# A change to a kernel

A Trainium2 kernel in Tile for eight cores. Each change is traced through the code before it is run; then its result is given, and at the end why.

## The inputs

From the reference program:

~~~python
D_MODEL = 2048
BATCH = 1
SEQ = 256
DEPTH = 1
N_MEM = 256
CONV_WIDTH = D_MODEL // 2
CONV_K = 3
HG_HEADS = 8
HG_KEY_DIM = 128
HG_VAL_DIM = D_MODEL // 2 // HG_HEADS
HG_FWIDTH = HG_HEADS * HG_KEY_DIM
HG_VWIDTH = HG_HEADS * HG_VAL_DIM
HG_CHUNK = 64
LOG_TINY = 1e-30
MEM_HEADS = 4
MEM_HEAD_DIM = D_MODEL // 2 // MEM_HEADS
MEM_WIDTH = MEM_HEADS * MEM_HEAD_DIM
BRANCH_WIDTH = D_MODEL // 2
N_BRANCH = 3
FFN_DIM = 256 * (-(-8 * D_MODEL // (3 * 256)))
RMS_EPS = 1e-6
IN_SPLITS = [CONV_WIDTH, CONV_WIDTH, CONV_WIDTH,
             HG_FWIDTH, HG_FWIDTH, HG_VWIDTH, HG_VWIDTH,
             MEM_WIDTH,
             D_MODEL, D_MODEL, D_MODEL]
N_IN = sum(IN_SPLITS)
kernel_name = 'hybrid_conv_hgrn2_memxattn_block'
_drawn_inputs = setup_float32
def setup_float32(seed: int = 0) -> dict:
    key = jax.random.key(0)
    ks = jax.random.split(key, 20)
    def nrm(k, shape, scale):
        return jax.random.normal(k, shape, jnp.float32) * scale
    def gain(k):
        return 1.0 + nrm(k, (DEPTH, D_MODEL), 0.02)
    return {
        'x': nrm(ks[0], (BATCH, SEQ, D_MODEL), 1.0),
        'mem': nrm(ks[1], (BATCH, N_MEM, D_MODEL), 1.0),
        'w_in': nrm(ks[2], (DEPTH, D_MODEL, N_IN), D_MODEL ** -0.5),
        'conv_mix_w': nrm(ks[3], (DEPTH, CONV_K, CONV_WIDTH), CONV_K ** -0.5),
        'hg_lower_bounds': nrm(ks[4], (DEPTH, HG_FWIDTH), 0.1),
        'hg_norm_w': 1.0 + nrm(ks[5], (DEPTH, HG_VWIDTH), 0.02),
        'w_mem_kv': nrm(ks[6], (DEPTH, D_MODEL, 2 * MEM_WIDTH), D_MODEL ** -0.5),
        'w_branch': nrm(ks[7], (DEPTH, N_BRANCH, BRANCH_WIDTH, D_MODEL), BRANCH_WIDTH ** -0.5),
        'w_out': nrm(ks[8], (DEPTH, D_MODEL, D_MODEL), D_MODEL ** -0.5),
        'norm_mix_pre': gain(ks[9]),
        'norm_mix_post': gain(ks[10]),
        'norm_mem': gain(ks[11]),
        'norm_ffn_pre': gain(ks[12]),
        'norm_ffn_post': gain(ks[13]),
        'w_ffn_up': nrm(ks[14], (DEPTH, D_MODEL, 2 * FFN_DIM), D_MODEL ** -0.5),
        'conv_ffn_w': nrm(ks[15], (DEPTH, CONV_K, FFN_DIM), CONV_K ** -0.5),
        'conv_ffn_b': nrm(ks[16], (DEPTH, FFN_DIM), 0.01),
        'w_ffn_down': nrm(ks[17], (DEPTH, FFN_DIM, D_MODEL), FFN_DIM ** -0.5),
    }
def setup_float32(seed=0):
    import zlib
    import numpy as np
    out = dict(_drawn_inputs(seed))
    spreads = {}
    factors = {'hg_norm_w': 27.154,
     'norm_mix_post': 3.478,
     'norm_mem': 8.0,
     'norm_ffn_pre': 3.504,
     'norm_ffn_post': 16.631,
     'conv_ffn_b': 24.296}
    for name, (base, spread) in spreads.items():
        noise = np.random.default_rng([zlib.crc32(name.encode()), seed]).standard_normal(out[name].shape)
        drawn = base * np.exp(spread * noise) if base else spread * noise
        out[name] = __import__('jax').numpy.asarray(drawn.astype(out[name].dtype))
    for name, factor in factors.items():
        out[name] = (out[name] * factor).astype(out[name].dtype)
    return out
def setup_inputs():
    return {k: jnp.asarray(v).astype(jnp.bfloat16) for k, v in setup_float32(0).items()}
~~~

## The kernel

This version passes the check below. Lines that stand in the diff are not repeated here, as marked.

~~~python
# ... lines 1 to 6 stand in the diff
ACTF = mybir.ActivationFunctionType
ALU = mybir.AluOpType
AX = mybir.AxisListType
ALL = ("core_a", "core_b", "hbm")
GROUPS = [list(range(8))]
EPS = 1e-6
TINY = 1e-30
LN2 = 0.6931471805599453
def input_shard_spec():
    return {
        "conv_mix_w": (None, None, ALL),
        "hg_lower_bounds": (None, ALL),
        "hg_norm_w": (None, ALL),
        "w_branch": (None, None, None, ALL),
        "w_out": (None, ALL, None),
        "conv_ffn_w": (None, None, ALL),
        "conv_ffn_b": (None, ALL),
        "w_ffn_down": (None, ALL, None),
    }
def _consts():
    import ml_dtypes
    p = np.arange(128)
    ident = np.eye(128, dtype=np.float32)
    ones = np.full((128, 128), 1.0 / 128, np.float32)
    cb = np.concatenate([ident, ones], 1).astype(ml_dtypes.bfloat16)
    blk = (p[:, None] // 8 == p[None, :] // 8).astype(np.float32) / 2048.0
    j, i = p[:, None], p[None, :]
    masks = []
    for w in (64, 32, 16, 8, 4, 2):
        m = (j // (2 * w) == i // (2 * w)) & (j % (2 * w) < w) & (i % (2 * w) >= w)
        masks.append(m)
    masks.append((j // 2 == i // 2) & (j <= i))
    mk = np.stack(masks, 1).astype(np.uint8)
    mk = np.repeat(mk[:, :, None, :], 2, axis=2)
    return cb, blk.astype(np.float32), np.ascontiguousarray(mk.reshape(128, 7 * 256))
def kernel(tc, ins, outs):
    nc = tc.nc
    V, S, PE, GP, SP = nc.vector, nc.scalar, nc.tensor, nc.gpsimd, nc.sync
    out = outs[0]
    cb_np, blk_np, mk_np = _consts()
    d_cb = nc.inline_tensor(cb_np, name="c_idones")
    d_blk = nc.inline_tensor(blk_np, name="c_blk")
# ... lines 49 to 54 stand in the diff
    w_br = ins["w_branch"][0]
    w_out = ins["w_out"][0]
    w_dn = ins["w_ffn_down"][0]
# ... lines 58 to 64 stand in the diff
        pp = st.enter_context(tc.psum_pool(name="pp", bufs=8))
        st.enter_context(tc.manual_schedule(engines={mybir.EngineType.PE, mybir.EngineType.Activation}))
# ... lines 67 to 121 stand in the diff
                         in_=ins["x"][0, bass.ds(pid * 16 + 128 * t, 16), :].rearrange("t (g c) -> (t g) c", g=8))
        wBr = []
        for b in range(3):
            t = chunk("wBr%d" % b) if b != 1 else wBr[0]
            o = 8 if b == 1 else 0
            load(t[:, o:o + 8, :], w_br[b].rearrange("(k p) n -> p k n", p=128))
            wBr.append(t)
        wO = chunk("wO")
        wOv = wO[:].rearrange("p a b -> p (a b)").rearrange("p (k n) -> p k n", k=2)
        for k in range(2):
            load(wOv[:, k, :], w_out[128 * k:128 * (k + 1), :])
        upr = w_up.rearrange("(k p) n -> p k n", p=128)
        def up_load(dst, c0, n):
            for h in range(2):
                load(dst[:, 8 * h:8 * h + 8, :], upr[:, 8 * h:8 * h + 8, bass.ds(pid * 704 + c0, n)])
        wU0, wU1, wU2, wU3 = [chunk("wU%d" % i) for i in range(4)]
        wU4 = cp.tile([128, 16, 384], BF, name="wU4")
        up_load(wU2[:, :, 0:192], 512, 192)
        load(wU2[:, :, 192:256], upr[:, :, bass.ds(pid * 704 + 5632 + 640, 64)])
        up_load(wU0, 0, 256)
        up_load(wU3, 5632, 256)
        up_load(wU1, 256, 256)
        up_load(wU4, 5632 + 256, 384)
        wUt = []
        for t_ in (wU0, wU1, wU2, wU3):
            wUt += [t_[:, :, 0:128], t_[:, :, 128:256]]
        wUt += [wU4[:, :, 128 * i:128 * i + 128] for i in range(3)]
        wD = []
        for c in range(3):
            t = chunk("wD%d" % c)
            tv = t[:].rearrange("p a b -> p (a b)").rearrange("p (k n) -> p k n", k=2)
            for k in range(2):
                r0 = 256 * c + 128 * k
# ... lines 155 to 192 stand in the diff
            for k in range(8):
                kk = 8 * h + k
                PE.transpose(pt[:, k, :], src[:, t, 128 * kk:128 * (kk + 1)], ident)
            if eng is V:
                V.tensor_tensor(dst[:, 8 * h:8 * h + 8, 128 * t:128 * (t + 1)], pt[:],
                                gain[:, 8 * h:8 * h + 8].unsqueeze(2).to_broadcast([128, 8, 128]), ALU.mult)
            else:
                for k in range(8):
                    kk = 8 * h + k
# ... lines 202 to 248 stand in the diff
        V.tensor_copy(par[:], pst[:])
        lb = cp.tile([128, 8], F32, name="lb")
        V.tensor_tensor(lb[:, 0:1], par[:, 35:36], par[:, 35:36], ALU.subtract)
        S.activation(lb[:, 1:2], lb[:, 0:1], ACTF.Exp)
        V.reciprocal(lb[:, 2:3], lb[:, 1:2])
        V.tensor_tensor(lb[:, 3:4], lb[:, 1:2], lb[:, 2:3], ALU.mult)
        V.tensor_tensor(lb[:, 4:5], lb[:, 3:4], lb[:, 3:4], ALU.subtract)
        V.tensor_scalar(lb[:, 4:5], lb[:, 4:5], 0.0, 1.0, ALU.max, ALU.min)
# ... lines 257 to 305 stand in the diff
            nb = 128 // w
            bv = bt[:].rearrange("p (n h w) -> p n h w", h=2, w=w)
            xv = X[:, l, :].rearrange("p (n h w) -> p n h w", h=2, w=w)
            ref = bv[:, :, 0, w - 1:w].to_broadcast([128, nb, w])
            V.tensor_tensor(xv[:, :, 0, :], ref, bv[:, :, 0, :], ALU.subtract)
            V.tensor_tensor(xv[:, :, 1, :], bv[:, :, 1, :], ref, ALU.subtract)
        V.tensor_scalar(X[:, 6, 0:128], bt[:, 0:128], -1.0, bt[:, 127:128], ALU.mult, ALU.add)
# ... lines 313 to 321 stand in the diff
            xv, gv = vw(X[:, l, :]), vw(G[:, l, :])
            V.tensor_tensor(gv[:, :, 0, :], xv[:, :, 0, :], vw(kt[:])[:, :, 0, :], ALU.mult)
            V.tensor_tensor(gv[:, :, 1, :], xv[:, :, 1, :], vw(qt[:])[:, :, 1, :], ALU.mult)
# ... lines 325 to 339 stand in the diff
                if l == 7:
                    PE.matmul(pg[:, 1, 0, :], lhsT=G[:, 6, 0:128], rhs=G[:, 6, 128:256], start=True, stop=True)
                    continue
                for c in range(2):
                    s = slice(128 * c, 128 * c + 128)
                    if l < 6:
                        PE.matmul(pg[:, l - l0, c, :], lhsT=G[:, l, s], rhs=G[:, l, s], start=True, stop=True)
                    else:
                        PE.matmul(pg[:, 0, c, :], lhsT=qb[:, 1, s], rhs=qb[:, 0, s], start=True, stop=True)
            for l in (l0, l0 + 1):
                if l == 7:
# ... lines 351 to 400 stand in the diff
            for c in range(2):
                PE.matmul(psc[:], lhsT=qT[:, c, 128 * t:128 * t + 128], rhs=kT[:, c, :], start=(c == 0), stop=(c == 1))
            mx = t2.tile([128, 1], F32, name="mx")
            V.reduce_max(mx[:], psc[:], axis=AX.X)
            V.tensor_scalar(mx[:], mx[:], -1.0 / 16, None, ALU.mult)
            pe_ = t2.tile([128, 256], F32, name="pe_", tag="f1", bufs=5)
            sm = t2.tile([128, 1], F32, name="sm")
            S.activation(pe_[:], psc[:], ACTF.Exp, bias=mx[:], scale=1.0 / 16, accum_out=sm[:])
            V.reciprocal(sm[:], sm[:])
# ... lines 410 to 448 stand in the diff
            m = t2.tile([128, 256], F32, name="rsm", tag="f1", bufs=5)
            V.tensor_tensor(m[:], a[:, 0, :], a[:, 1, :], ALU.add)
            return m
        def rstd_a(v):
            sq = t2.tile([128, 256], BF, name="sqj", tag="hb", bufs=3)
            ss = t2.tile([128, 1], F32, name="ssq")
            S.activation(sq[:], v, ACTF.Square, accum_out=ss[:])
            return ss
        def rstd_b(ss):
            pr = ps([128, 1])
            PE.matmul(pr[:], lhsT=blk[:], rhs=ss[:], start=True, stop=True)
            r = t2.tile([128, 1], F32, name="rsd")
            V.tensor_scalar(r[:], pr[:], EPS, None, ALU.add)
# ... lines 462 to 468 stand in the diff
            for b in (1, 0, 2):
                for k in range(8):
                    w = wBr[b][:, (8 if b == 1 else 0) + k, 128 * c:128 * c + 128]
                    PE.matmul(pb_[:, b, :], lhsT=w, rhs=yr[b][:, k, ts], start=(k == 0), stop=(k == 7))
            pr = t2.tile([128, 3, 128], F32, name="mpr")
            V.scalar_tensor_tensor(pr[:], gt[:, c, :, ts], 1.0, pb_[:], ALU.add, ALU.mult)
            V.tensor_tensor(pr[:, 0, :], pr[:, 0, :], pr[:, 1, :], ALU.add)
            V.tensor_tensor(mg[:, c, :], pr[:, 0, :], pr[:, 2, :], ALU.add)
        def mix_out(mg):
            part = big([128, 2048], BF, "part")
            for n in range(4):
                po_ = ps([128, 512])
                for c in range(2):
                    PE.matmul(po_[:], lhsT=mg[:, c, :], rhs=wOv[:, c, 512 * n:512 * n + 512], start=(c == 0), stop=(c == 1))
                if n % 2 == 0:
                    S.mul(part[:, 512 * n:512 * n + 512], po_[:], 0.5)
                else:
# ... lines 486 to 492 stand in the diff
            V.scalar_tensor_tensor(m[:], m[:], r[:], gains["norm_mix_post"][:], ALU.mult, ALU.mult)
            V.tensor_tensor(x1[:, t, :], m[:], xres[:, t, :], ALU.add)
            ss2 = rstd_a(x1[:, t, :])
            yield
            r2 = rstd_b(ss2)
            h2 = t2.tile([128, 256], BF, name="h2", tag="hb", bufs=3)
            V.scalar_tensor_tensor(h2[:], x1[:, t, :], r2[:], gains["norm_ffn_pre"][:], ALU.mult, ALU.mult)
            yield
            pt = ps([128, 2, 128], BF)
            for c in range(2):
                PE.transpose(pt[:, c, :], h2[:, 128 * c:128 * c + 128], ident)
# ... lines 504 to 514 stand in the diff
        merge_c(0, 1, mg0)
        psf = ps([128, 64], BF)
        PE.transpose(psf[:], stf[:], ident[0:64, 0:64])
        fpar = cp.tile([128, 64], F32, name="fpar")
# ... lines 519 to 537 stand in the diff
            for k in range(16):
# ... lines 539 to 544 stand in the diff
            for i_, c in enumerate((5, 0, 1, 2, 3, 4)):
                n = 64 if c == 5 else 128
                p = up_tile(t, c)
# ... lines 548 to 558 stand in the diff
                    V.tensor_tensor(act[0:64, t, 5, :], p[64:128, :], ge[0:64, :], ALU.mult)
                else:
                    pv = up_tile(t, 6 + c)
                    between(2 * i_ + 1)
                    V.tensor_tensor(act[:, t, c, :], pv[:], ge[:], ALU.mult)
        def down_half(t):
            part = big([128, 2048], BF, "part")
            for n in range(4):
                pd = ps([128, 512])
                for i, c in enumerate((5, 0, 1, 2, 3, 4)):
                    q = 64 if c == 5 else 128
                    PE.matmul(pd[:], lhsT=act[0:q, t, c, :], rhs=wD[c][0:q, 512 * n:512 * n + 512],
                              start=(i == 0), stop=(i == 5))
                if n % 2 == 0:
                    S.copy(part[:, 512 * n:512 * n + 512], pd[:])
                else:
# ... lines 575 to 597 stand in the diff
~~~

## The check

Each version is built for the chip and then run in the instruction-level simulator with its race detector on. The run must end, and the outputs must be finite and agree with the reference within bounds. A version can fail by a data race, a semaphore race, a deadlock, NaN or inf, wrong values, a read of memory that it has not written, or a refusal by the build. The simulator fills memory that was never written with NaN and refuses most reads of bytes that still belong to an earlier tile. Tile gives a tile its slot at its first write; tiles of one tag take their slots in the order in which the code first writes them, while other ready work may be reordered; a deadlock over slots is found when the kernel is built. The race detector takes semaphore waits and drains, with what follows from them, as order. Queue order serves between TensorE's matmuls and transposes, except in the row-tile case below; on another engine it does not order a compute instruction's write after an earlier compute instruction's read, whatever the distance. It also counts as data races, when nothing orders them, two engines on one PSUM bank and 32-partition quadrant, reads included; two matmuls from different row tiles of one tiling mode into one bank and quadrant; and two Pool instructions in which different Q7 cores both read or both write the same 16 partitions, the cores being counted from each operand's start partition. A wait on an engine's compute instruction covers its earlier compute instructions. Most reads of SBUF or PSUM bytes last written under another tensor's name are refused, padding included.

## Change 1, to the kernel above

~~~diff
--- before.py
+++ after.py
@@ -1,6 +1,7 @@
 import numpy as np
 import concourse.bass as bass
 from concourse import mybir
+from concourse.libnrt import CoreAddress, get_dma_mask_from_physical
 F32 = mybir.dt.float32
 BF = mybir.dt.bfloat16
 U8 = mybir.dt.uint8
@@ -49,6 +50,7 @@
     d_mk = nc.inline_tensor(mk_np, name="c_masks")
     pid = SP.snap(SP.partition_id())
     hd = SP.snap(pid // 2)
+    par2 = SP.snap(pid % 2)
     w_in = ins["w_in"][0]
     w_mkv = ins["w_mem_kv"][0]
     w_up = ins["w_ffn_up"][0]
@@ -58,7 +60,7 @@
     import contextlib
     with contextlib.ExitStack() as st:
         cp = st.enter_context(tc.sbuf_pool(name="cp", bufs=1))
-        wp = st.enter_context(tc.sbuf_pool(name="wp", bufs=8))
+        wp = st.enter_context(tc.sbuf_pool(name="wp", bufs=7))
         xp = st.enter_context(tc.sbuf_pool(name="xp", bufs=2))
         tp = st.enter_context(tc.sbuf_pool(name="tp", bufs=1))
         t2 = st.enter_context(tc.sbuf_pool(name="t2", bufs=2))
@@ -67,55 +69,83 @@
         def ps(shape, dt=F32):
             return pp.tile(shape, dt, name="ps", tag="ps")
         def big(shape, dt, nm):
-            return tp.tile(shape, dt, name=nm, tag="rr", bufs=4)
+            return tp.tile(shape, dt, name=nm, tag="rr", bufs=3)
+        idones = cp.tile([128, 256], BF, name="idones")
+        S.dma_start(out=idones[:], in_=d_cb[:, :])
+        ident, ones = idones[:, 0:128], idones[:, 128:256]
+        stgA = cp.tile([16, 128], BF, name="stgA")
+        S.dma_start(out=stgA[:], in_=ins["norm_mix_pre"][0].rearrange("(k p) -> k p", p=128))
+        S.preload_act_table_set("natural_log_exp_and_others")
+        masks = cp.tile([128, 7, 2, 128], U8, name="masks")
+        stg = cp.tile([64, 128], BF, name="stg")
+        stf = cp.tile([64, 128], BF, name="stf")
+        fo = tp.tile([128, 2, 256], F32, name="fo")
+        sc = tp.tile([128, 2, 128], BF, name="sc")
+        u = tp.tile([128, 258], F32, name="u")
+        gb = cp.tile([128, 6, 258], F32, name="gb")
+        GP.memset(stg[:], 0.0)
+        GP.dma_start(out=stg[35:36, :], in_=ins["hg_lower_bounds"][:, :])
+        GP.dma_start(out=stg[16:32, :], in_=ins["norm_mem"][0].rearrange("(k p) -> k p", p=128))
+        GP.dma_start(out=stg[32:35, :], in_=ins["conv_mix_w"][0])
+        GP.dma_start(out=stg[36:37, :], in_=ins["hg_norm_w"][:, :])
+        GP.memset(stf[:], 0.0)
+        GP.memset(fo[:], 1.0)
+        GP.memset(sc[:], 0.0)
+        GP.memset(u[:, 0:2], 0.0)
+        GP.memset(gb[:, :, 0:2], 0.0)
+        def cvec(val, nm):
+            t = cp.tile([128, 1], F32, name=nm)
+            V.memset(t[:], val)
+            return t
+        epst, two50, ln50, mhalf = cvec(EPS, "epst"), cvec(2.0 ** -50, "two50"), cvec(-50.0 * LN2, "ln50"), cvec(-0.5, "mhalf")
+        zero = cvec(0.0, "zero")
+        onesf = cp.tile([128, 128], F32, name="onesf")
+        V.memset(onesf[:], 1.0)
         bulk = []
-        def load(dst, src, free=False):
+        def load(dst, src):
             i = SP.dma_start(out=dst, in_=src)
-            if not free and len(bulk) >= 16:
+            if len(bulk) >= 3:
                 tc.add_manual_dep(i.ins, bulk[-3].ins.name,
                                   mybir.DependencyInfo(mybir.DependencyClass.Sync, mybir.DependencyReason.DATA),
                                   reason="few bulk loads in flight")
             bulk.append(i)
         def chunk(name):
             return wp.tile([128, 16, 256], BF, name=name, tag="w")
-        def seg(dst, src, split=1):
-            r = src.rearrange("(k p) n -> p k n", p=128)
-            n = 16 // split
-            for h in range(split):
-                load(dst[:, n * h:n * h + n, :], r[:, n * h:n * h + n, :])
-        S.preload_act_table_set("natural_log_exp_and_others")
+        def cols(name, src, off):
+            t = chunk(name)
+            r = src[:, bass.ds(off, 256)].rearrange("(k p) n -> p k n", p=128)
+            for h in range(2):
+                load(t[:, 8 * h:8 * h + 8, :], r[:, 8 * h:8 * h + 8, :])
+            return t
         xin = xp.tile([128, 2, 2048], BF, name="xin", tag="x8")
         load(xin[:, 0, :], ins["x"][0, 0:128, :])
         load(xin[:, 1, :], ins["x"][0, 128:256, :])
-        stgA = cp.tile([16, 128], BF, name="stgA")
-        S.dma_start(out=stgA[:], in_=ins["norm_mix_pre"][0].rearrange("(k p) -> k p", p=128))
-        idones = cp.tile([128, 256], BF, name="idones")
-        S.dma_start(out=idones[:], in_=d_cb[:, :])
-        ident, ones = idones[:, 0:128], idones[:, 128:256]
-        wA = chunk("wA")
-        seg(wA[:, :, 0:128], w_in[:, bass.ds(pid * 128 + 4096, 128)])
-        seg(wA[:, :, 128:256], w_in[:, bass.ds(pid * 128 + 3072, 128)])
-        wB = chunk("wB")
-        seg(wB[:, :, 0:128], w_in[:, bass.ds(pid * 128 + 5120, 128)])
+        wP1 = cols("wP1", w_in, hd * 256 + par2 * 1024 + 4096)
+        wP2 = cols("wP2", w_in, hd * 256 + par2 * 3072 + 3072)
         mem = xp.tile([128, 2, 2048], BF, name="mem", tag="x8")
         load(mem[:, 0, :], ins["mem"][0, 0:128, :])
         load(mem[:, 1, :], ins["mem"][0, 128:256, :])
-        seg(wB[:, :, 128:256], w_in[:, bass.ds(pid * 128 + 6144, 128)])
-        wK = chunk("wK")
-        seg(wK, w_mkv[:, bass.ds(hd * 256, 256)], 2)
-        wV = chunk("wV")
-        seg(wV[:, :, 0:128], w_mkv[:, bass.ds(pid * 128 + 1024, 128)])
-        seg(wV[:, :, 128:256], w_in[:, bass.ds(pid * 128 + 1024, 128)])
-        wC = chunk("wC")
-        seg(wC[:, :, 0:128], w_in[:, bass.ds(pid * 128 + 2048, 128)])
-        wQ = chunk("wQ")
-        seg(wQ, w_in[:, bass.ds(hd * 256 + 7168, 256)], 2)
-        seg(wC[:, :, 128:256], w_in[:, bass.ds(pid * 128, 128)])
-        wG = []
-        for b in range(3):
-            g = chunk("wG%d" % b)
-            seg(g, w_in[:, bass.ds(pid * 256 + 8192 + 2048 * b, 256)], 2)
-            wG.append(g)
+        SP.dma_start(out=masks[:].rearrange("p a b c -> p (a b c)"), in_=d_mk[:, :])
+        wP3 = cols("wP3", w_mkv, hd * 256 + par2 * 1024)
+        wP4 = cols("wP4", w_in, (1 - par2) * 7168 + hd * 256)
+        wP5 = cols("wP5", w_in, hd * 256 + par2 * 1024 + 1024)
+        wG = [cols("wG0", w_in, pid * 256 + 8192)]
+        blk = cp.tile([128, 128], F32, name="blk")
+        SP.dma_start(out=blk[:], in_=d_blk[:, :])
+        for i in range(3):
+            SP.dma_start(out=stf[5 * i:5 * i + 5, :],
+                         in_=ins["conv_ffn_w"][0][i, 0:640].rearrange("(k p) -> k p", p=128))
+        wG.append(cols("wG1", w_in, pid * 256 + 8192 + 2048))
+        SP.dma_start(out=stf[15:18, 0:64], in_=ins["conv_ffn_w"][0][:, 640:704])
+        SP.dma_start(out=stf[18:23, :], in_=ins["conv_ffn_b"][0, 0:640].rearrange("(k p) -> k p", p=128))
+        SP.dma_start(out=stf[23:24, 0:64], in_=ins["conv_ffn_b"][0:1, 640:704])
+        wG.append(cols("wG2", w_in, pid * 256 + 8192 + 4096))
+        gains = {}
+        for name in ("norm_mix_post", "norm_ffn_pre", "norm_ffn_post"):
+            t = cp.tile([128, 256], BF, name="r_" + name)
+            src = ins[name][0:1, :].rearrange("o (g c) -> o g c", g=8).to_broadcast([16, 8, 256])
+            SP.dma_start(out=t[:], in_=src)
+            gains[name] = t
         xres = cp.tile([128, 2, 256], BF, name="xres")
         for t in range(2):
             SP.dma_start(out=xres[:, t, :],
@@ -155,38 +185,28 @@
                 n = min(128, 704 - r0)
                 load(tv[0:n, k, :], w_dn[r0:r0 + n, :])
                 wD.append(tv[:, k, :])
-        stg = cp.tile([64, 128], BF, name="stg")
-        GP.memset(stg[:], 0.0)
-        GP.dma_start(out=stg[35:36, :], in_=ins["hg_lower_bounds"][:, :])
-        GP.dma_start(out=stg[16:32, :], in_=ins["norm_mem"][0].rearrange("(k p) -> k p", p=128))
-        GP.dma_start(out=stg[32:35, :], in_=ins["conv_mix_w"][0])
-        GP.dma_start(out=stg[36:37, :], in_=ins["hg_norm_w"][:, :])
-        stf = cp.tile([64, 128], BF, name="stf")
-        GP.memset(stf[:], 0.0)
-        masks = cp.tile([128, 7, 2, 128], U8, name="masks")
-        GP.dma_start(out=masks[:].rearrange("p a b c -> p (a b c)"), in_=d_mk[:, :])
-        for i in range(3):
-            GP.dma_start(out=stf[6 * i:6 * i + 5, :],
-                         in_=ins["conv_ffn_w"][0][i, 0:640].rearrange("(k p) -> k p", p=128))
-            GP.dma_start(out=stf[6 * i + 5:6 * i + 6, 0:64], in_=ins["conv_ffn_w"][0][i:i + 1, 640:704])
-        GP.dma_start(out=stf[18:23, :], in_=ins["conv_ffn_b"][0, 0:640].rearrange("(k p) -> k p", p=128))
-        GP.dma_start(out=stf[23:24, 0:64], in_=ins["conv_ffn_b"][0:1, 640:704])
-        blk = cp.tile([128, 128], F32, name="blk")
-        GP.dma_start(out=blk[:], in_=d_blk[:, :])
-        gains = {}
-        for name in ("norm_mix_post", "norm_ffn_pre", "norm_ffn_post"):
-            t = cp.tile([128, 256], BF, name="r_" + name)
-            src = ins[name][0:1, :].rearrange("o (g c) -> o g c", g=8).to_broadcast([16, 8, 256])
-            GP.dma_start(out=t[:], in_=src)
-            gains[name] = t
-        def cvec(val, nm):
-            t = cp.tile([128, 1], F32, name=nm)
-            V.memset(t[:], val)
-            return t
-        epst, two50, ln50, mhalf = cvec(EPS, "epst"), cvec(2.0 ** -50, "two50"), cvec(-50.0 * LN2, "ln50"), cvec(-0.5, "mhalf")
-        zero = cvec(0.0, "zero")
-        onesf = cp.tile([128, 128], F32, name="onesf")
-        V.memset(onesf[:], 1.0)
+        rF = cp.tile([128, 256], F32, name="rF")
+        rI = cp.tile([128, 256], F32, name="rI")
+        rQ, rG, rV, rCB, rCC, rCV = [cp.tile([128, 256], BF, name="r" + n) for n in ("Q", "G", "V", "CB", "CC", "CV")]
+        kT = cp.tile([128, 2, 256], BF, name="kT")
+        qT = cp.tile([128, 2, 256], BF, name="qT")
+        yr = [cp.tile([128, 8, 256], BF, name="yr%d" % b) for b in range(3)]
+        mixr = [cp.tile([128, 8, 256], BF, name="mixr%d" % t) for t in range(2)]
+        h2r = [cp.tile([128, 8, 16, 16], BF, name="h2r%d" % t) for t in range(2)]
+        hold = tc.collective(replica_groups=GROUPS, sems=12, shared_outs=[
+            t[:] for t in [rF, rI, rQ, rG, rV, rCB, rCC, rCV, kT, qT] + yr + mixr + h2r])
+        cc = hold.__enter__()
+        def pair_send(slot, sends, arrive):
+            sem = cc.sems[slot]
+            for arm in tc.SwitchCoreId([mybir.EngineType.Pool], n=128):
+                phys = arm.pa.phys
+                for dst, src, j in sends(phys % 2):
+                    to = CoreAddress.from_physical(phys - phys % 2 + j)
+                    cc.remote_dma(dst, src, remote_sem=sem, pid=to.pnc, routing_id=to.rid,
+                                  dma_engine_mask=get_dma_mask_from_physical(phys, phys - phys % 2 + j))
+            cc.wait_inc(sem, 32, acquire=[t for t in arrive])
+        def halves(e, even, odd):
+            return lambda par: [((odd if par else even)[:], e[:, j, :], j) for j in range(2)]
         junk = big([128, 2048], BF, "junk")
         def trans(src, dst, gain, h, t, eng):
             pt = ps([128, 8, 128], BF)
@@ -202,47 +222,52 @@
                     S.activation(dst[:, kk, 128 * t:128 * (t + 1)], pt[:, k, :], ACTF.Copy, scale=gain[:, kk:kk + 1])
         def sumsq(src, ss, t):
             S.activation(junk[:], src[:, t, :], ACTF.Square, accum_out=ss[:, t:t + 1])
-        def inv_rms(ss, nm):
+        def inv_rms_a(ss, nm):
             rt = cp.tile([128, 2], F32, name=nm + "r")
             S.activation(rt[:], ss[:], ACTF.Ln, bias=epst[:], scale=1.0 / 2048)
             S.activation(rt[:], rt[:], ACTF.Exp, scale=-0.5)
             dg = tp.tile([128, 2, 128], F32, name=nm + "dg", tag="dg")
             for t in range(2):
                 V.tensor_scalar(dg[:, t, :], ident, rt[:, t:t + 1], None, ALU.mult)
+            return dg
+        def inv_rms_b(dg, nm):
             pr = ps([128, 256])
             PE.matmul(pr[:], lhsT=onesf[:], rhs=dg[:].rearrange("p a b -> p (a b)"), start=True, stop=True)
             R = cp.tile([128, 256], F32, name=nm + "R")
             S.copy(R[:], pr[:])
-            return rt, R
+            return R
         pstA = ps([128, 16], BF)
         PE.transpose(pstA[:], stgA[:], ident[0:16, 0:16])
         gx = cp.tile([128, 16], F32, name="gx")
         V.tensor_copy(gx[:], pstA[:])
         hT = cp.tile([128, 16, 256], BF, name="hT")
         ssx = cp.tile([128, 2], F32, name="ssx")
+        sumsq(xin, ssx, 0)
+        sumsq(xin, ssx, 1)
         trans(xin, hT, gx, 0, 0, V)
-        sumsq(xin, ssx, 0)
         trans(xin, hT, gx, 0, 1, V)
-        trans(xin, hT, gx, 1, 0, V)
-        trans(xin, hT, gx, 1, 1, S)
-        sumsq(xin, ssx, 1)
-        def proj(w, c0, rhs, tok=None):
-            n = 256 if tok is None else 128
-            sl = slice(0, 256) if tok is None else slice(128 * tok, 128 * tok + 128)
-            p = ps([128, n])
+        trans(xin, hT, gx, 1, 0, S)
+        trans(xin, hT, gx, 1, 1, V)
+        def proj(w, c0, rhs, out=None):
+            p = ps([128, 256]) if out is None else out
             for k in range(16):
-                PE.matmul(p[:], lhsT=w[:, k, c0:c0 + 128], rhs=rhs[:, k, sl], start=(k == 0), stop=(k == 15))
+                PE.matmul(p[:] if out is None else p, lhsT=w[:, k, c0:c0 + 128], rhs=rhs[:, k, :],
+                          start=(k == 0), stop=(k == 15))
             return p
-        def proj_tok(w, c0, lhs, dst, r):
-            p = ps([128, 2, 128])
-            for t in range(2):
-                for k in range(16):
-                    PE.matmul(p[:, t, :], lhsT=lhs[:, k, 128 * t:128 * (t + 1)], rhs=w[:, k, c0:c0 + 128],
-                              start=(k == 0), stop=(k == 15))
-            for t in range(2):
-                S.activation(dst[:, t, :], p[:, t, :], ACTF.Copy, scale=r[:, t:t + 1])
-        p_f = proj(wA, 0, hT)
-        rx, Rx = inv_rms(ssx, "x")
+        def proj2(w, rhs):
+            p = ps([128, 2, 256])
+            for c in range(2):
+                proj(w, 128 * c, rhs, p[:, c, :])
+            return p
+        def scaled(p, R, dt):
+            e = t2.tile([128, 2, 256], dt, name="e%d" % (dt == F32), bufs=1 if dt == F32 else 2)
+            V.tensor_tensor(e[:], p[:], R[:].unsqueeze(1).to_broadcast([128, 2, 256]), ALU.mult)
+            return e
+        dgx = inv_rms_a(ssx, "x")
+        p1 = proj2(wP1, hT)
+        Rx = inv_rms_b(dgx, "x")
+        e1 = scaled(p1, Rx, F32)
+        pair_send(0, halves(e1, rF, rI), [rF[:], rI[:]])
         pst = ps([128, 64], BF)
         PE.transpose(pst[:], stg[:], ident[0:64, 0:64])
         par = cp.tile([128, 64], F32, name="par")
@@ -257,49 +282,43 @@
         V.tensor_scalar(lb[:, 5:6], lb[:, 4:5], TINY, None, ALU.add)
         V.tensor_scalar(lb[:, 6:7], lb[:, 4:5], -1.0, 1.0, ALU.mult, ALU.add)
         V.tensor_tensor(lb[:, 7:8], lb[:, 5:6], lb[:, 6:7], ALU.add)
+        p2 = proj2(wP2, hT)
+        e2 = scaled(p2, Rx, BF)
+        pair_send(1, halves(e2, rQ, rG), [rQ[:], rG[:]])
         def t1(nm, shape=(128, 256), dt=F32):
             return tp.tile(list(shape), dt, name=nm)
         ef, Lf, l2, sg, kt, lf, bt = [t1(n) for n in ("ef", "Lf", "l2", "sg", "kt", "lf", "bt")]
-        V.tensor_tensor(ef[:], p_f[:], Rx[:], ALU.mult)
-        V.tensor_scalar(ef[:], ef[:], -75.0, None, ALU.max)
+        V.tensor_scalar(ef[:], rF[:], -75.0, None, ALU.max)
         S.activation(ef[:], ef[:], ACTF.Exp, scale=-1.0)
         S.activation(Lf[:], ef[:], ACTF.Ln, bias=two50[:], scale=2.0 ** -50)
         S.activation(l2[:], ef[:], ACTF.Ln, bias=lb[:, 7:8], scale=lb[:, 5:6])
         S.activation(sg[:], Lf[:], ACTF.Exp, bias=ln50[:], scale=-1.0)
+        mT = xp.tile([128, 16, 256], BF, name="mT", tag="x8")
+        ssm = cp.tile([128, 2], F32, name="ssm")
+        gm = par[:, 16:32]
+        trans(mem, mT, gm, 0, 0, S)
+        trans(mem, mT, gm, 0, 1, V)
+        sumsq(mem, ssm, 0)
+        trans(mem, mT, gm, 1, 0, V)
+        sumsq(mem, ssm, 1)
+        trans(mem, mT, gm, 1, 1, V)
+        dgm = inv_rms_a(ssm, "m")
         V.scalar_tensor_tensor(lf[:], l2[:], -50.0 * LN2, Lf[:], ALU.add, ALU.subtract)
         for c in range(2):
             s = slice(128 * c, 128 * c + 128)
             V.tensor_tensor_scan(bt[:, s], lf[:, s], zero[:].to_broadcast([128, 128]), 0.0, ALU.add, ALU.add)
         V.scalar_tensor_tensor(kt[:], ef[:], lb[:, 6:7], sg[:], ALU.mult, ALU.mult)
-        fo = t1("fo", (128, 2, 256))
-        GP.memset(fo[:], 1.0)
         odd = lf[:].rearrange("p (n h) -> p n h", h=2)[:, :, 1]
         fov = fo[:].rearrange("p a (n h) -> p a n h", h=2)
         S.activation(fov[:, 0, :, 1], odd, ACTF.Exp)
         S.activation(fov[:, 1, :, 1], odd, ACTF.Exp, scale=-1.0)
-        def silu(p, dst, scale):
-            z = t2.tile([128, 256], F32, name="z", tag="f1", bufs=5)
+        def silu(z, dst, scale):
             zc = t2.tile([128, 256], F32, name="zc", tag="f1", bufs=5)
-            V.tensor_tensor(z[:], p[:], Rx[:], ALU.mult)
-            V.tensor_scalar(zc[:], z[:], -40.0, None, ALU.max)
+            V.tensor_scalar(zc[:], z, -40.0, None, ALU.max)
             S.activation(zc[:], zc[:], ACTF.Exp, scale=-1.0)
             S.activation(zc[:], zc[:], ACTF.Ln, bias=1.0)
             S.activation(zc[:], zc[:], ACTF.Exp, scale=-1.0)
-            V.scalar_tensor_tensor(dst, z[:], scale, zc[:], ALU.mult, ALU.mult)
-        p_q = proj(wA, 128, hT)
-        qt = t1("qt")
-        silu(p_q, qt[:], 128.0 ** -0.5)
-        vt = t1("vt", (128, 2, 128), BF)
-        proj_tok(wB, 0, hT, vt[:], rx)
-        mT = xp.tile([128, 16, 256], BF, name="mT", tag="x8")
-        ssm = cp.tile([128, 2], F32, name="ssm")
-        gm = par[:, 16:32]
-        trans(mem, mT, gm, 0, 0, V)
-        trans(mem, mT, gm, 0, 1, S)
-        trans(mem, mT, gm, 1, 0, V)
-        trans(mem, mT, gm, 1, 1, S)
-        sumsq(mem, ssm, 0)
-        sumsq(mem, ssm, 1)
+            V.scalar_tensor_tensor(dst, z, scale, zc[:], ALU.mult, ALU.mult)
         X = t1("X", (128, 7, 256))
         G = t1("G", (128, 7, 256), BF)
         for l, w in enumerate((64, 32, 16, 8, 4, 2)):
@@ -313,9 +332,14 @@
         V.tensor_copy(X[:, 6, 128:256], bt[:, 128:256])
         S.activation(X[:, 0:4, :], X[:, 0:4, :], ACTF.Exp)
         S.activation(X[:, 4:7, :], X[:, 4:7, :], ACTF.Exp)
-        p_g = proj(wB, 128, hT)
-        sgg = t1("sgg")
-        silu(p_g, sgg[:], 1.0)
+        qt = t1("qt")
+        silu(rQ[:], qt[:], 128.0 ** -0.5)
+        p3 = proj2(wP3, mT)
+        Rm = inv_rms_b(dgm, "m")
+        e3 = scaled(p3, Rm, BF)
+        pair_send(2, lambda p: [(rV[:], e3[:, j, :], j) if p else
+                                (kT[:].rearrange("p a b -> p (a b)"), e3[:].rearrange("p a b -> p (a b)"), j)
+                                for j in range(2)], [kT[:], rV[:]])
         for l, w in enumerate((64, 32, 16, 8, 4, 2, 128)):
             def vw(t):
                 return t.rearrange("p (n h w) -> p n h w", h=2, w=w)
@@ -325,15 +349,24 @@
         qb = t1("qb", (128, 2, 256), BF)
         V.tensor_tensor(qb[:, 0, :], qt[:], fo[:, 0, :], ALU.mult)
         V.tensor_tensor(qb[:, 1, :], kt[:], fo[:, 1, :], ALU.mult)
-        sc = t1("sc", (128, 2, 128), BF)
-        GP.memset(sc[:], 0.0)
         sct = t1("sct", (128, 128), BF)
-        kT = t1("kT", (128, 2, 256), BF)
-        qT = t1("qT", (128, 2, 256), BF)
-        pk = [proj(wK, 128 * c, mT) for c in range(2)]
-        rm, Rm = inv_rms(ssm, "m")
-        for c in range(2):
-            V.tensor_tensor(kT[:, c, :], pk[c][:], Rm[:], ALU.mult)
+        sgg = t1("sgg")
+        silu(rG[:], sgg[:], 1.0)
+        rIb = t1("rIb", dt=BF)
+        V.tensor_copy(rIb[:], rI[:])
+        p4 = proj2(wP4, hT)
+        e4 = scaled(p4, Rx, BF)
+        pair_send(3, lambda p: [(rCB[:], e4[:, j, :], j) if p else
+                                (qT[:].rearrange("p a b -> p (a b)"), e4[:].rearrange("p a b -> p (a b)"), j)
+                                for j in range(2)], [qT[:], rCB[:]])
+        vt = t1("vt", (128, 2, 128), BF)
+        mv = t1("mv", (128, 2, 128), BF)
+        def tok_major(src, dst):
+            p = ps([128, 2, 128], BF)
+            for t in range(2):
+                PE.transpose(p[:, t, :], src[:, 128 * t:128 * t + 128], ident)
+            S.copy(dst[:], p[:])
+        tok_major(rIb, vt)
         for l0 in range(0, 8, 2):
             pg = ps([128, 2, 2, 128])
             for l in (l0, l0 + 1):
@@ -351,50 +384,26 @@
                     S.copy(sct[:], pg[:, 1, 0, :])
                 else:
                     V.copy_predicated(sc[:], masks[:, l, :, :], pg[:, l - l0, :, :])
-        mv = t1("mv", (128, 2, 128), BF)
-        proj_tok(wV, 0, mT, mv[:], rm)
-        p_cc = proj(wV, 128, hT)
-        ccs = t1("ccs")
-        V.tensor_tensor(ccs[:], p_cc[:], Rx[:], ALU.mult)
-        V.tensor_tensor(ccs[:], ccs[:], Rx[:], ALU.mult)
+        p5 = proj2(wP5, hT)
+        e5 = scaled(p5, Rx, BF)
+        pair_send(4, halves(e5, rCC, rCV), [rCC[:], rCV[:]])
         po = ps([128, 256])
         PE.matmul(po[:, 0:128], lhsT=vt[:, 0, :], rhs=sc[:, 0, :], start=True, stop=True)
         PE.matmul(po[:, 128:256], lhsT=vt[:, 0, :], rhs=sct[:], start=True, stop=False)
         PE.matmul(po[:, 128:256], lhsT=vt[:, 1, :], rhs=sc[:, 1, :], start=False, stop=True)
         osq = t1("osq", dt=BF)
         S.activation(osq[:], po[:], ACTF.Square)
-        p_cv = proj(wC, 0, hT)
-        pn = ps([128, 256])
-        PE.matmul(pn[:], lhsT=ones, rhs=osq[:], start=True, stop=True)
-        ro = t1("ro")
-        S.activation(ro[:], pn[:], ACTF.Ln, bias=epst[:])
-        S.activation(ro[:], ro[:], ACTF.Exp, scale=-0.5)
-        V.tensor_tensor(ro[:], ro[:], sgg[:], ALU.mult)
-        yb = t1("yb", dt=BF)
-        V.scalar_tensor_tensor(yb[:], po[:], par[:, 36:37], ro[:], ALU.mult, ALU.mult)
-        yr = [cp.tile([128, 8, 256], BF, name="yr%d" % b) for b in range(3)]
-        ycc = tc.collective(replica_groups=GROUPS, shared_outs=[t[:] for t in yr], sems=3)
-        cc = ycc.__enter__()
-        def gather_y(i, b, src):
-            n = cc.remote_dma_broadcast_einops(yr[b][:], src[:], remote_sem=cc.sems[i], repeat="R p f -> S p R f")
-            cc.wait_inc(cc.sems[i], n, acquire=[yr[b][:]])
-        gather_y(0, 1, yb)
-        u = t1("u", (128, 258))
-        GP.memset(u[:, 0:2], 0.0)
-        V.tensor_tensor(u[:, 2:258], p_cv[:], ccs[:], ALU.mult)
-        cv = t1("cv")
-        V.tensor_scalar(cv[:], u[:, 0:256], par[:, 32:33], None, ALU.mult)
-        V.scalar_tensor_tensor(cv[:], u[:, 1:257], par[:, 33:34], cv[:], ALU.mult, ALU.add)
-        V.scalar_tensor_tensor(cv[:], u[:, 2:258], par[:, 34:35], cv[:], ALU.mult, ALU.add)
-        V.tensor_tensor(cv[:], cv[:], Rx[:], ALU.mult)
-        for c in range(2):
-            p = proj(wQ, 128 * c, hT)
-            V.tensor_tensor(qT[:, c, :], p[:], Rx[:], ALU.mult)
-        p_cb = proj(wC, 128, hT)
-        ya = t1("ya", dt=BF)
-        V.tensor_tensor(ya[:], p_cb[:], cv[:], ALU.mult)
-        gather_y(1, 0, ya)
-        pT = t1("pT", (128, 2, 256), BF)
+        gt = cp.tile([128, 2, 3, 256], BF, name="gt")
+        zgs = []
+        def gate(b, c):
+            p = proj(wG[b], 128 * c, hT)
+            zg = t2.tile([128, 256], F32, name="zg", tag="f1", bufs=5)
+            V.tensor_tensor(zg[:], p[:], Rx[:], ALU.mult)
+            zgs.append((zg, b, c))
+        def gate_tanh():
+            for zg, b, c in zgs:
+                S.activation(gt[:, c, b, :], zg[:], ACTF.Tanh, scale=0.5)
+            zgs.clear()
         pbs = []
         for t in range(2):
             psc = ps([128, 256])
@@ -410,39 +419,53 @@
             pb = t2.tile([128, 256], BF, name="pb", tag="hb", bufs=3)
             V.tensor_scalar(pb[:], pe_[:], sm[:], None, ALU.mult)
             pbs.append(pb)
+        pn = ps([128, 256])
+        PE.matmul(pn[:], lhsT=ones, rhs=osq[:], start=True, stop=True)
+        ro = t1("ro")
+        S.activation(ro[:], pn[:], ACTF.Ln, bias=epst[:])
+        S.activation(ro[:], ro[:], ACTF.Exp, scale=-0.5)
         S.preload_act_table_set("gelu_apprx_tanh_and_others")
-        gt = cp.tile([128, 2, 3, 256], BF, name="gt")
-        def gate(b, c, tok):
-            sl = slice(0, 256) if tok is None else slice(128 * tok, 128 * tok + 128)
-            p = proj(wG[b], 128 * c, hT, tok)
-            zg = t2.tile([128, 256], F32, name="zg", tag="f1", bufs=5)
-            V.tensor_tensor(zg[:, sl], p[:], Rx[:, sl], ALU.mult)
-            S.activation(gt[:, c, b, sl], zg[:, sl], ACTF.Tanh, scale=0.5)
-        gate(0, 0, 0)
-        gate(0, 1, 0)
+        V.tensor_tensor(ro[:], ro[:], sgg[:], ALU.mult)
+        yb = t1("yb", dt=BF)
+        V.scalar_tensor_tensor(yb[:], po[:], par[:, 36:37], ro[:], ALU.mult, ALU.mult)
+        def gather_y(b, src):
+            sem = cc.sems[5 + b]
+            n = cc.remote_dma_broadcast_einops(yr[b][:], src[:], remote_sem=sem, repeat="R p f -> S p R f")
+            cc.wait_inc(sem, n, acquire=[yr[b][:]])
+        gather_y(1, yb)
+        V.tensor_tensor(u[:, 2:258], rCV[:], rCC[:], ALU.mult)
+        cv = t1("cv")
+        V.tensor_scalar(cv[:], u[:, 0:256], par[:, 32:33], None, ALU.mult)
+        V.scalar_tensor_tensor(cv[:], u[:, 1:257], par[:, 33:34], cv[:], ALU.mult, ALU.add)
+        V.scalar_tensor_tensor(cv[:], u[:, 2:258], par[:, 34:35], cv[:], ALU.mult, ALU.add)
+        ya = t1("ya", dt=BF)
+        V.tensor_tensor(ya[:], rCB[:], cv[:], ALU.mult)
+        gather_y(0, ya)
+        gate(0, 0)
+        tok_major(rV, mv)
+        pT = t1("pT", (128, 2, 256), BF)
         ptp = ps([128, 2, 256], BF)
         for t in range(2):
             for m in range(2):
                 PE.transpose(ptp[:, m, 128 * t:128 * t + 128], pbs[t][:, 128 * m:128 * m + 128], ident)
         S.copy(pT[:], ptp[:])
-        gate(1, 0, 0)
+        gate(0, 1)
         pym = ps([128, 256])
         for m in range(2):
             PE.matmul(pym[:], lhsT=mv[:, m, :], rhs=pT[:, m, :], start=(m == 0), stop=(m == 1))
         ym = t1("ym", dt=BF)
         S.copy(ym[:], pym[:])
-        gather_y(2, 2, ym)
-        ycc.__exit__(None, None, None)
-        gate(1, 1, 0)
-        gate(2, 0, 0)
-        gate(2, 1, 0)
-        def exchange_sum(part, nm):
-            rr = big([128, 8, 256], BF, nm + "r")
-            with tc.collective(replica_groups=GROUPS, shared_outs=[rr[:]], sems=1) as cc:
-                n = cc.remote_dma_broadcast_einops(
-                    rr[:], part[:], remote_sem=cc.sems[0], rearrange="R (S t) (g c) -> S (t g) R c",
-                    sizes=dict(S=8, t=16, g=8, c=256))
-                cc.wait_inc(cc.sems[0], n, acquire=[rr[:]])
+        gather_y(2, ym)
+        gate_tanh()
+        for b in (1, 2):
+            for c in range(2):
+                gate(b, c)
+            gate_tanh()
+        def exchange_sum(part, rr, slot):
+            n = cc.remote_dma_broadcast_einops(
+                rr, part[:], remote_sem=cc.sems[slot], rearrange="R (S t) (g c) -> S (t g) R c",
+                sizes=dict(S=8, t=16, g=8, c=256))
+            cc.wait_inc(cc.sems[slot], n, acquire=[rr])
             a = big([128, 4, 256], F32, "rsa")
             V.tensor_tensor(a[:], rr[:, 0:4, :], rr[:, 4:8, :], ALU.add)
             V.tensor_tensor(a[:, 0:2, :], a[:, 0:2, :], a[:, 2:4, :], ALU.add)
@@ -462,7 +485,6 @@
             GP.tensor_tensor(r[:], r[:], mhalf[:], ALU.pow)
             return r
         x1 = cp.tile([128, 2, 256], F32, name="x1")
-        h2r = [cp.tile([128, 8, 16, 16], BF, name="h2r%d" % t) for t in range(2)]
         def merge_c(t, c, mg):
             ts = slice(128 * t, 128 * t + 128)
             pb_ = ps([128, 3, 128])
@@ -486,7 +508,7 @@
                     V.tensor_scalar(part[:, 512 * n:512 * n + 512], po_[:], 0.5, None, ALU.mult)
             return part
         def chain1(t, part):
-            m = exchange_sum(part, "mix%d" % t)
+            m = exchange_sum(part, mixr[t][:], 8 + t)
             ss = rstd_a(m[:])
             yield
             r = rstd_b(ss)
@@ -504,11 +526,10 @@
             hs = t2.tile([128, 8, 2, 16], BF, name="hs")
             for c in range(2):
                 V.tensor_copy(hs[:, :, c, :], pt[:, c, :].rearrange("p (t g) -> p g t", g=8))
-            with tc.collective(replica_groups=GROUPS, shared_outs=[h2r[t][:]], sems=1) as cc:
-                n = cc.remote_dma_broadcast_einops(
-                    h2r[t][:].rearrange("p r k t -> p r (k t)"), hs[:].rearrange("p g c t -> p (g c t)"),
-                    remote_sem=cc.sems[0], repeat="R p f -> S p R f")
-                cc.wait_inc(cc.sems[0], n, acquire=[h2r[t][:]])
+            n = cc.remote_dma_broadcast_einops(
+                h2r[t][:].rearrange("p r k t -> p r (k t)"), hs[:].rearrange("p g c t -> p (g c t)"),
+                remote_sem=cc.sems[10 + t], repeat="R p f -> S p R f")
+            cc.wait_inc(cc.sems[10 + t], n, acquire=[h2r[t][:]])
             yield
         mg0 = t2.tile([128, 2, 128], BF, name="mg")
         merge_c(0, 0, mg0)
@@ -519,19 +540,15 @@
         V.tensor_copy(fpar[:], psf[:])
         ch = chain1(0, mix_out(mg0))
         next(ch)
-        for b in range(3):
-            for c in range(2):
-                gate(b, c, 1)
-        next(ch)
         mg1 = t2.tile([128, 2, 128], BF, name="mg")
         merge_c(1, 0, mg1)
-        next(ch)
         merge_c(1, 1, mg1)
-        next(ch)
         ch1 = chain1(1, mix_out(mg1))
+        for _ in range(3):
+            next(ch)
         next(ch1)
-        gb = cp.tile([128, 6, 258], F32, name="gb")
-        GP.memset(gb[:, :, 0:2], 0.0)
+        ffnr = xp.tile([128, 2, 8, 256], BF, name="ffnr", tag="x8")
+        fr = xp.tile([128, 2, 8, 256], BF, name="fr", tag="x8")
         act = cp.tile([128, 2, 6, 128], BF, name="act")
         def up_tile(t, c):
             p = ps([128, 128])
@@ -539,6 +556,9 @@
                 PE.matmul(p[:].rearrange("p (r t) -> p r t", r=8), lhsT=wUt[c][:, k, :],
                           rhs=h2r[t][:, :, k, :], start=(k == 0), stop=(k == 15))
             return p
+        def tap(n, i, c):
+            j = 15 + i if c == 5 else 5 * i + c
+            return fpar[0:n, j:j + 1]
         def up_half(t, between):
             ts = slice(2 + 128 * t, 130 + 128 * t)
             b0 = 128 * t
@@ -548,11 +568,11 @@
                 between(2 * i_)
                 S.copy(gb[0:n, c, ts], p[0:n, :])
                 cv_ = t2.tile([128, 128], F32, name="cvf", tag="f1", bufs=5)
-                V.tensor_scalar(cv_[0:n, :], gb[0:n, c, b0:b0 + 128], fpar[0:n, c:c + 1], fpar[0:n, 18 + c:19 + c],
+                V.tensor_scalar(cv_[0:n, :], gb[0:n, c, b0:b0 + 128], tap(n, 0, c), fpar[0:n, 18 + c:19 + c],
                                 ALU.mult, ALU.add)
                 for i in (1, 2):
                     V.scalar_tensor_tensor(cv_[0:n, :], gb[0:n, c, b0 + i:b0 + i + 128],
-                                           fpar[0:n, 6 * i + c:6 * i + c + 1], cv_[0:n, :], ALU.mult, ALU.add)
+                                           tap(n, i, c), cv_[0:n, :], ALU.mult, ALU.add)
                 ge = t2.tile([128, 128], F32, name="ge", tag="f1", bufs=5)
                 S.activation(ge[0:n, :], cv_[0:n, :], ACTF.Gelu_apprx_tanh)
                 if c == 5:
@@ -575,23 +595,26 @@
                     V.tensor_copy(part[:, 512 * n:512 * n + 512], pd[:])
             return part
         def chain2(t, part):
-            m = exchange_sum(part, "ffn%d" % t)
+            m = exchange_sum(part, ffnr[:, t, :, :], t)
             ss = rstd_a(m[:])
             yield
             r = rstd_b(ss)
             V.scalar_tensor_tensor(m[:], m[:], r[:], gains["norm_ffn_post"][:], ALU.mult, ALU.mult)
             fo_ = t2.tile([128, 256], BF, name="fin", tag="hb", bufs=3)
             V.tensor_tensor(fo_[:], m[:], x1[:, t, :], ALU.add)
-            fr = big([128, 8, 256], BF, "fr")
-            with tc.collective(replica_groups=GROUPS, shared_outs=[fr[:]], sems=1) as cc:
-                n = cc.remote_dma_broadcast_einops(fr[:], fo_[:], remote_sem=cc.sems[0], repeat="R p f -> S p R f")
-                cc.wait_inc(cc.sems[0], n, acquire=[fr[:]])
-            SP.dma_start(out=out[0, 128 * t:128 * t + 128, :].rearrange("(R t) (g c) -> (t g) R c", R=8, g=8), in_=fr[:])
+            n = cc.remote_dma_broadcast_einops(fr[:, t, :, :], fo_[:], remote_sem=cc.sems[2 + t], repeat="R p f -> S p R f")
+            cc.wait_inc(cc.sems[2 + t], n, acquire=[fr[:, t, :, :]])
+            SP.dma_start(out=out[0, 128 * t:128 * t + 128, :].rearrange("(R t) (g c) -> (t g) R c", R=8, g=8),
+                         in_=fr[:, t, :, :])
             yield
         up_half(0, lambda i: next(ch1) if i in (5, 7, 9) else None)
+        hold.__exit__(None, None, None)
+        hold = tc.collective(replica_groups=GROUPS, sems=4, shared_outs=[ffnr[:], fr[:]])
+        cc = hold.__enter__()
         c20 = chain2(0, down_half(0))
         next(c20)
         up_half(1, lambda i: next(c20) if i == 6 else None)
         c21 = chain2(1, down_half(1))
         next(c21)
         next(c21)
+        hold.__exit__(None, None, None)
~~~

### Trace

1. Hunks in order.
 - Import of `CoreAddress` and `get_dma_mask_from_physical`; new register `par2`.
 - `wp` bufs 8 to 7; tag `rr` bufs 4 to 3.
 - Constants, staging rows and memsets move up. `load` bounds loads from the fourth on. Weight chunks become wP1..wP5 and wG0..2.
 - `stf` rows are repacked. New `cp` tiles rF, rI, six r tiles and `mixr`; kT and qT move from `tp` to `cp`. One collective has 12 semaphores, and `pair_send` is new.
 - `proj2`, `scaled` (t2 tiles e0, e1), `tok_major` and a deferred gate tanh.
 - Exchange buffers become `mixr`, `ffnr` and `fr`, the last two under tag x8. A second collective has 4 semaphores.

2. Column offsets. Starts in `w_in` are conv 0, 1024, 2048; q 3072; f 4096; i 5120; gate 6144; memory q 7168; branch gates 8192.
 - `hd * 256 + par2 * 1024 + 4096` gives f on an even core and i on an odd one.
 - wP2 gives 3072 or 6144. wP4 gives 7168 or 0. wP5 gives 1024 or 2048. wP3 gives k or v.
 - For pid 5, hd is 2 and half j=1 starts at column 640, which is 128*5. In the sends by halves each core receives its own 128 columns.
 - Even cores send rF, rQ, kT, qT, rCC; odd cores send rI, rG, rV, rCB, rCV. The receivers' names agree.

3. Semaphores. Slots 0..4 serve pairs, `5 + b` gives 5..7, `8 + t` gives 8 and 9, `10 + t` gives 10 and 11. That is 12 distinct slots. The second hold uses 0, 1, 2, 3. In a pair stage two cores each send one DMA to each j, so each core receives two. At 16 apiece `cc.wait_inc(sem, 32, ...)` is the full sum, and the Trainium skill's DMA page says only the full increment means that data has landed. How the builder treats a remote DMA to the sender's own core is not printed.

4. Generators. `chain1` yields four times: `ch` advances once plus `range(3)`, and `ch1` once plus i = 5, 7, 9. `between` is called with 0, 2, 3, 4, 5, ... 11, so all three occur. `hold.__exit__` follows the fourth advance of ch1. `chain2` uses the rebound `cc`, after both chain1 generators have finished.

5. Could `wp` with 7 slots deadlock? First-write order is wP1..wP5 (0-4), wG0..2 (5-7), wBr0, wBr2, wO (8-10), wU2, wU0, wU3, wU1 (11-14), wD0..2 (15-17). Chunk 7 needs wP1's slot, freed by p1. Chunk 11 needs wP5, freed by p5. Chunk 14 needs wG2, freed by the gates. Chunk 17 needs wO, freed by `mix_out(mg1)`. Each release precedes the need in PE's order, so no cycle appears.

6. Tag `rr` with 3 slots begins with junk, part0, rsa0, part1 (junk's slot), rsa1 (part0's slot); the parts of `down_half` and their rsa tiles follow. Part0's sends precede rsa1, so there is no cycle among these five. Tag x8: xin, mem, mT, ffnr (mem's slot), fr (mT's slot); mem and mT are finished by p3. Tag f1 holds at most two zg at a time against five slots.

7. `stf`: row `5*i + c` for c below 5, row 15+i for c = 5, bias at 18+c. `tap` returns the same indices. `GP.memset(stf[:], 0.0)` precedes the DMAs, so rows 24..63 are written too. The taps are right.

8. New operands. `scaled` reads one PSUM input and the SBUF tile R. `tok_major` transposes BF sources into a BF PSUM tile, with rI first cast to rIb. `proj2` keeps two accumulation groups in one bank, but one after the other: group 0 stops before group 1 starts, and its data stays. These are legal.

9. Does SBUF still hold everything? Two slots shrink (8192 and 4096 bytes) while many tiles appear, and every omitted line stands in the diff, so a total can be formed. Bytes per partition, padded to 32.
 - `cp` small and staging: idones 512, stgA 256, masks 1792, stg and stf 512, gb 6208, five cvec 160, onesf and blk 1024, gains 1536, xres 1024. Sum 13024.
 - `cp` continued: wU4 12288, rF and rI 2048, six r tiles 3072, kT and qT 2048, yr 12288, mixr 8192, h2r 8192. Running 61152.
 - `cp` end: gx 64, hT 8192, four two-column tiles 128, two R 2048, par 256, lb 32, fpar 256, gt 3072, x1 2048, act 3072. Total 80320.
 - `wp` 7 * 8192 = 57344. `xp` 2 * 8192 = 16384. `rr` 3 * 4096 = 12288. Running 166336.
 - `tp` rest: fo 2048, sc 512, u 1056, dg 1024, seven of ef..bt 7168, X 7168, G 3584, qt 1024, qb 1024, sct 256, sgg 1024, rIb 512, vt 512, mv 512, osq 512, ro 1024, yb 512, cv 1024, ya 512, pT 1024, ym 512. Sum 32544. Running 198880.
 - `t2`: e1 2048, e0 2 * 1024, f1 5 * 1024, hb 3 * 512, mx, sm, ssq, rsd 256, mpr 3072, mg 1024, hs 1024. Sum 16128.
 - Total 215008.

10. The limit. The Trainium skill's SBUF page gives 224 KiB active per partition less 16 KiB of descriptor scratch, about 208 KiB, which is 212992 bytes. The total exceeds it by 2016.

11. Cross-check against the passing version. Its `cp` lacks rF, rI, the six r tiles and mixr, and has kT and qT in `tp`: 64960. `wp` is 65536, `xp` 16384, `rr` 16384. The rest of `tp` is 35104 (kT, qT and ccs in, rIb out). `t2` without the e tiles is 12032. Total 210400, which fits with 2592 to spare. The change adds 2048 + 3072 + 8192 + 512 + 4096 = 17920 and removes 8192 + 4096 + 1024 = 13312, a growth of 4608. That is more than the room left.

12. Could slots be shared to save the 2016 bytes? Each tag reserves `bufs` slots of its largest tile, all pools stay open in one `ExitStack`, and no new tile borrows an old tag except ffnr and fr, already counted in x8. The two mixr tiles have distinct names in `cp`, so they do not share.

13. Weighing. Dataflow, semaphore counts, slot order and taps trace cleanly as far as printed. The space sum is met first, at build time, on every schedule. The doubt is that the 16 KiB reserve is stated as approximate and the builder's exact limit is not printed; were it 2 KiB looser, the pair sends to the core itself would be the riskiest remaining access, covered by the wait for 32. The forecast is a refusal for lack of SBUF.

Verdict before the run: the build refuses it (chance of passing: 29 in 100).

### Result

The version was refused by the build.

~~~text
ValueError: Not enough space for pool "t2" with 15.75 kb per partition, max_allocated=0 in MemoryType.SB. There was 13.625 kb per partition left
Pool allocated at kernel.py:75
~~~

## Trying a fix

Step 9 found it: its `t2` sum of 16128 bytes is the message's 15.75 kb. The 13.625 kb left is 13952 bytes, so 2176 must go. `e1`, `e0` and `mpr` hold 7168 bytes at disjoint times; one tag of two slots needs 4096.

~~~diff
--- before.py
+++ after.py
@@ -261,5 +261,5 @@
             return p
         def scaled(p, R, dt):
-            e = t2.tile([128, 2, 256], dt, name="e%d" % (dt == F32), bufs=1 if dt == F32 else 2)
+            e = t2.tile([128, 2, 256], dt, name="e%d" % (dt == F32), tag="em", bufs=2)
             V.tensor_tensor(e[:], p[:], R[:].unsqueeze(1).to_broadcast([128, 2, 256]), ALU.mult)
             return e
@@ -493,5 +493,5 @@
                     w = wBr[b][:, (8 if b == 1 else 0) + k, 128 * c:128 * c + 128]
                     PE.matmul(pb_[:, b, :], lhsT=w, rhs=yr[b][:, k, ts], start=(k == 0), stop=(k == 7))
-            pr = t2.tile([128, 3, 128], F32, name="mpr")
+            pr = t2.tile([128, 3, 128], F32, name="mpr", tag="em", bufs=2)
             V.scalar_tensor_tensor(pr[:], gt[:, c, :, ts], 1.0, pb_[:], ALU.add, ALU.mult)
             V.tensor_tensor(pr[:, 0, :], pr[:, 0, :], pr[:, 1, :], ALU.add)
~~~

`t2` falls by 3072 bytes to 13056, which leaves 896. The first writes in the shared tag are `e1` to `e5`, then `mpr`; `e3` to `e5` and the first two `mpr` tiles wait for sends that depend on nothing later, and the last two `mpr` tiles for VectorE's work on the first two, so no slot cycle appears, and every tile is written whole before it is read. The new wait is `e3` on the sends of `e1`. The larger risk is a fault that the refusal hid, above all in `pair_send`, whose arms and self sends have not run yet. Chance of passing: 66 in 100.

The patched version passed the check.

The patched version passed (not run on a chip), so the shared tag cures the shortage and the pair sends hold in the check. It gives up some overlap. `e1`, `e0` and `mpr` are not in use "at disjoint times": `e2` may be written while `e1` is being sent. "The new wait is `e3` on the sends of `e1`" is incomplete, as the first `mpr` tiles now also wait for `e4` and `e5`.

## Why change 1 failed

The deciding rule, that a pool must fit in what the others leave, comes from the message; that each tag reserves `bufs` slots of its largest tile is Tile's rule, and the `t2` sum formed by it equals the message's figure. Before the change the same sums left about 2.5 KB of room, and it grew the demand by 4608 bytes. The patch takes back 3072 of them, more than the shortage.

On a chip. The build refuses this version, so no program exists and nothing reaches a chip.

The trace in hindsight. The forecast was right. Step 9 decided it, and its other sums recount. Step 10's difference from 212992 is right, but the 2016 bytes that steps 10 and 12 take as the shortage are too few: the message gives 2176, so the 2 KiB of step 13 would not have covered it either. The gap of 160 bytes lies in the builder's limit or in a reservation that the sums omit; the printed code does not say which. Step 11's 2592 spare rests on the same limit; if the same 160 bytes are missing there, 2432 remains, and the passing kernel still fits. The refusal settles step 13's doubt about the approximate reserve: it was no looser. Step 3's open point, the sends to the sender's own core and the wait for 32, was first run in the patched version, and the check accepted both.

To carry over. When a change adds long-lived tiles and trims slot counts to pay for them, add up every pool in bytes with `bufs` times each tag's largest tile. Compare the growth with the room the earlier version had, since here 4608 bytes met about 2.5 KB.
